# A change to a kernel

A Trainium2 kernel in raw Bass. Each change is traced through the code before it is run; then its result is given, and at the end why.

## The inputs

From the reference program:

~~~python
D_MODEL = 1024
BATCH = 1
SEQ = 512
DEPTH = 1
GRID_W = 64
CTX_LEN = 256
D_MIX = D_MODEL
ML_HEADS = 4
ML_HEAD_DIM = 128
ML_WIDTH = ML_HEADS * ML_HEAD_DIM
HG_HEADS = 4
HG_HEAD_DIM = 128
HG_WIDTH = HG_HEADS * HG_HEAD_DIM
ML_COLS = 4 * ML_WIDTH + 4 * ML_HEADS
HG_COLS = 5 * HG_WIDTH
IN_COLS = ML_COLS + HG_COLS
CONV_W = 3
D_FF = 2816
ML_CHUNK = 64
HG_CHUNK = 32
N_MOD = 6
EPS = 1e-6
F32 = jnp.float32
DEPTH_2 = 2
SB_HEADS = 4
SB_HEAD_DIM = 64
Q_BLOCK = 128
RET_HEADS = 4
RET_QK_DIM = 64
RET_V_DIM = 128
RET_CHUNK = 128
ROPE_BASE = 10000.0
POOL_GROUPS = 4
POOL_GROUP_DIM = 64
POOL_WINDOWS = (2, 4, 8, 16)
N_BRANCHES = 3
SB_W = SB_HEADS * SB_HEAD_DIM
RET_QK_W = RET_HEADS * RET_QK_DIM
RET_V_W = RET_HEADS * RET_V_DIM
POOL_W = POOL_GROUPS * POOL_GROUP_DIM
SPLITS = (SB_W, SB_W, SB_W, RET_QK_W, RET_QK_W, RET_V_W, RET_V_W, POOL_W, N_BRANCHES * D_MODEL)
D_IN = SB_W * 3 + RET_QK_W * 2 + RET_V_W * 2 + POOL_W + N_BRANCHES * D_MODEL
def setup_inputs(seed=0):
    out = dict(first_inputs(seed))
    for name, value in second_inputs(seed + 1).items():
        if name != "x":
            out[name + "_2"] = value
    return out
def setup_inputs(seed=0):
    import zlib
    import numpy as np
    out = dict(_drawn_inputs(seed))
    spreads = {}
    factors = {'mlstm_norm_w': 3.033,
     'hgrn_lb_logits': 8.0,
     'g_ffn1_2': 4.332,
     'pool_scale_2': 23.045,
     'g_ffn2_2': 38.364,
     'g_final_2': 22.72,
     'g_mix_2': 4.499}
    for name, (base, spread) in spreads.items():
        noise = np.random.default_rng([zlib.crc32(name.encode()), seed]).standard_normal(out[name].shape)
        drawn = base * np.exp(spread * noise) if base else spread * noise
        out[name] = __import__('jax').numpy.asarray(drawn.astype(out[name].dtype))
    for name, factor in factors.items():
        out[name] = (out[name] * factor).astype(out[name].dtype)
    return out
~~~

## The kernel

This version passes the check below. Parts that the changes do not touch are left out, as marked.

~~~python
from contextlib import ExitStack
import concourse.bass as bass
import numpy as np
from concourse import mybir
F32 = mybir.dt.float32
F32R = mybir.dt.float32r
U8 = mybir.dt.uint8
ALU = mybir.AluOpType
ACT = mybir.ActivationFunctionType
P = 128
D = 1024
KD = D // P
T = 512
FF = 2816
KF = FF // P
EPS = 1e-6
LAYERS = 2
SLAB = 256
SB_HEADS, SB_DIM = 4, 64
RET_HEADS, RET_DIM = 4, 64
TT = T // P
UP_STEPS = FF // SLAB
# ... lines 23 to 25 left out
PAD = 16
# ... lines 27 to 31 left out
TA = T + CT
TAT = TA // P
GRID = (T // 64, 64)
ML_HEADS, HG_HEADS = 4, 4
# ... lines 36 to 49 left out
OUT1_SLABS = D // SLAB
# ... lines 51 to 56 left out
N_COL = n_col
# ... lines 58 to 75 left out
HG_USE = uses_[0]
OUT1_USE = HG_USE + HG_HEADS
UP1_USE = OUT1_USE + OUT1_SLABS // 2
DOWN1_USE = UP1_USE
BASE_USE = DOWN1_USE + KD // 2
OUT1_AT = 2 + IN1_SLABS
# ... lines 82 to 84 left out
NORMS1 = 4
# ... lines 86 to 91 left out
MIX_SLABS, MIX_USES = 30, 24
SB_USE, FILL_USE, RET_USE, BRANCH_USE = 2, 1, 6, (6, 10)
RET_ORDER = (0, 1, 3, 2)
def build(nc, io):
    with ExitStack() as ctx:
        base = [(nc.sbuf_base + 63) // 64 * 64]
        def place(name, shape, dt, at=None):
            size = int(np.prod(shape[1:])) * (1 if dt == U8 else 4)
            if at is None:
                at = base[0]
                base[0] = (at + size + 63) // 64 * 64
            return nc.alloc_sbuf_tensor_at(name, shape, dt, offset=at)
        def sem(name):
            return ctx.enter_context(nc.semaphore(name))
        x = place("x", [P, KD, T], F32)
        hh = place("hh", [P, KD, T], F32R)
        hl = place("hl", [P, KD, T], F32R)
        raw_at = base[0]
        raw = [place(f"raw{b}", [P, 8, SLAB], F32) for b in range(2)]
        whi = [place(f"whi{b}", [P, 8, SLAB], F32R) for b in range(2)]
        wlo = [place(f"wlo{b}", [P, 8, SLAB], F32R) for b in range(2)]
        modraw = raw + [place(f"modraw{b}", [P, 8, SLAB], F32, raw_at + 4 * 8 * SLAB * b) for b in range(2, 6)]
        arena = base[0]
        TILE = 4 * T
        uh = place("uh", [P, KF, T], F32R)
        ul = place("ul", [P, KF, T], F32R)
        scratch = base[0]
        sil = [place(f"sil{b}", [P, 2, T], F32) for b in range(2)]
        ut = place("ut", [P, 2, T], F32)
        sq = [place(f"sq{b}", [P, T], F32, scratch + b * TILE) for b in range(2)]
        std = place("std", [P, T], F32, scratch + 2 * TILE)
        rstd = place("rstd", [P, T], F32, scratch + 3 * TILE)
        hn = [place(f"hn{b}", [P, T], F32, scratch + (4 + b) * TILE) for b in range(2)]
        ident = place("ident", [P, P], F32)
        ones = place("ones", [P, P], F32)
        eps = place("eps", [P, 1], F32)
        col = place("col", [P, N_COL], F32)
        pad_at = (base[0] + 63) // 64 * 64
# ... lines 130 to 134 left out
        wsc = place("wsc", [P, 3, KD], F32)
# ... lines 136 to 141 left out
        VW = HEAD_DIM + 1
        nought = place("nought", [1, 2 * VW], mybir.dt.bfloat16)
        emt = place("emt", [P, 2, TT, ML_HEADS], F32)
        def tile_at(name, shape, n, dt=F32):
            return place(name, shape, dt, int(arena + n * TILE))
# ... lines 147 to 156 left out
        GI = [tile_at(f"gi{d}", [4, TA], 28.0625 + 1.5 * d) for d in range(2)]
        GF = [tile_at(f"gf{d}", [4, TA], 31.0625 + 1.5 * d) for d in range(2)]
# ... lines 159 to 174 left out
        ym_h = tile_at("ym_h", [P, 4, T], 36, F32R)
        ym_l = tile_at("ym_l", [P, 4, T], 40, F32R)
# ... lines 177 to 197 left out
        yh_h = place("yh_h", [P, HG_HEADS, TA], F32R, scratch)
        yh_l = tile_at("yh_l", [P, HG_HEADS, TA], 30, F32R)
# ... lines 200 to 206 left out
        mrstd = place("mrstd", [P, T], F32, pad_at)
# ... lines 208 to 222 left out
        sp_ = tile_at("sp", [P, LIVE_ALL], 27)
# ... lines 224 to 237 left out
        gates = tile_at("gates", [P, 3, 2, T], 24.5)
        mg = tile_at("mg", [P, 2, T], 8)
# ... lines 240 to 246 stand in the diff
        hi_done, split_done, slab_used = sem("hi_done"), sem("split_done"), sem("slab_used")
        tick, vtick, stick, atick = sem("pool_tick"), sem("dve_tick"), sem("sync_tick"), sem("act_tick")
        pm_free = [sem("pm_free0"), sem("pm_free1")]
        sq_done, sq_added, sq_summed, std_done, rstd_done = sem("sq_done"), sem("sq_added"), sem("sq_summed"), sem("std_done"), sem("rstd_done")
        hn_done, hh_done, hl_done = sem("hn_done"), sem("hh_done"), sem("hl_done")
        hidden_done = sem("hidden_done")
        const_loaded, const_made = sem("const_loaded"), sem("const_made")
        x_loaded, ctx_loaded = sem("x_loaded"), sem("ctx_loaded")
# ... lines 255 to 274 left out
        x_mixed, usilu_done, centred, up_product = sem("x_mixed"), sem("usilu_done"), sem("centred"), sem("up_product")
# ... lines 276 to 279 left out
        z_ready, abs_done, exp_done, ln_done = sem("z_ready"), sem("abs_done"), sem("exp_done"), sem("ln_done")
        sp_done, sp_masked, logw_ready, w_done, w_masked, sb_out = (
            sem("sp_done"), sem("sp_masked"), sem("logw_ready"), sem("w_done"), sem("w_masked"), sem("sb_out"))
        sb_hi = sem("sb_hi")
        win_done, pd_done, pool_out, pool_scaled, pool_hi, pool_done = (
            sem("win_done"), sem("pd_done"), sem("pool_out"), sem("pool_scaled"), sem("pool_hi"), sem("pool_done"))
        s_ready, a_done, ret_out, ret_sq, ret_ss, ret_log, ret_rstd, ret_y = (
            sem("s_ready"), sem("a_done"), sem("ret_out"), sem("ret_sq"), sem("ret_ss"), sem("ret_log"), sem("ret_rstd"),
# ... lines 288 to 294 stand in the diff
            return col[:, COL_AT[name] + at:COL_AT[name] + at + n]
        def mod_col(part, k, ctx_=0):
            return modc[:, KD * part + k, ctx_:ctx_ + 1]
        def live(d, j):
            return slice(P * j, T) if d == 0 else slice(0, P * j + P)
        def ffn_gain(l, f):
# ... lines 301 to 306 stand in the diff
            (r0, r1), (c0, c1) = (((max(0, e - 1), n + min(0, e - 1)) for e, n in zip((tap // 3, tap % 3), GRID)))
            dr, dc = tap // 3 - 1, tap % 3 - 1
            return ap[:, r0:r1, c0:c1], (slice(r0 - dr, r1 - dr), slice(c0 - dc, c1 - dc))
# ... lines 310 to 332 left out
        def ffn_slab(l, f):
            return BASE_SLAB + l * (2 * FFN_SLABS + MIX_SLABS) + f * (FFN_SLABS + MIX_SLABS)
        def ffn_use(l, f):
            return BASE_USE + l * (2 * FFN_USES + MIX_USES) + f * (FFN_USES + MIX_USES)
# ... lines 337 to 348 left out
        def _(sp):
# ... lines 350 to 368 left out
            for i, (name, c0) in enumerate(IN1):
# ... lines 370 to 373 left out
                if name == "gate":
                    src = io["w_in"][0].rearrange("(h k p) n -> h p k n", p=P, h=2)[i - 6][:, :, c0:c0 + P]
                    dst = raw[i % 2][:].rearrange("p k n -> p (k n)")[:, 0:KD // 2 * P].rearrange("p (k n) -> p k n", n=P)
# ... lines 377 to 404 left out
            def ffn(l, f):
# ... lines 406 to 412 left out
                s1 = s0 + 2 * UP_STEPS
                w2v = w2[l].rearrange("(h k p) n -> h p k n", p=P, h=2)
                down_loads(s1, w2v)
            def mix(l):
# ... lines 417 to 423 left out
                with sp.Fori(0, 4) as j:
# ... lines 425 to 430 left out
                    for k0, n, name in ((0, 2, "sb"), (2, 4, "ret"), (6, 2, "pool")):
                        sp.dma_start(raw[1][:, k0:k0 + n, :], slab_view(io[f"w_branch_{name}_2"], l, SLAB * j)).then_inc(raw_loaded[1], 16)
                with sp.Fori(0, 2) as j:
                    for b in range(2):
                        sp.wait_ge(split_done, s0 + 26 + b - 1 + 2 * j)
                        sp.sem_inc(stick, 1)
                        sp.dma_start(raw[b][:], slab_view(io["w_out_2"], l, SLAB * (2 * j + b))).then_inc(raw_loaded[b], 16)
            for l in range(LAYERS):
                ffn(l, 0)
# ... lines 440 to 447 stand in the diff
        def loads_before(l, stage, b):
            n = (BASE_SLAB - 2) // 2 + l * (2 * FFN_SLABS + MIX_SLABS) // 2 + (EXTRA * l if b == 1 else 0)
# ... lines 450 to 455 left out
        def _(pool):
# ... lines 457 to 554 left out
            def up_step(q, j):
                split(UP1_AT + 4 + 2 * j, 0, up_loads + 3 + j)
                hidden_product(q, j)
                split(UP1_AT + 5 + 2 * j, 1, up_loads + 3 + j)
                hidden_low(q, j)
# ... lines 560 to 569 left out
            with pool.Fori(2, KD) as n:
                for b in range(2):
                    split(DOWN1_AT + b + 2 * n, b, down_loads + 1 + n, DOWN_K * P)
            for l in range(LAYERS):
# ... lines 574 to 579 stand in the diff
                    act.wait_ge(sq_added, 8 * n + k - 1)
                nc.scalar.activation(sq[k % 2][:, 0:W], src[:, k, :], ACT.Square).then_inc(sq_done, 1)
        def act_high(k, gain):
            at = bass.ds(k, 1)
            nc.scalar.activation(hh[:, at, :], x[:, at, :], ACT.Copy, scale=col[:, bass.ds(gain + k, 1)]).then_inc(hh_done, 1)
        def act_squares_down(act, n, u1, high=None):
            with act.Fori(0, KD // 2) as j:
                for i in range(2):
                    act.wait_ge(pm_free[i], u1 + 1 + j)
                    if high is not None:
                        act.sem_inc(atick, 1)
                        act_high(2 * j + i, high)
                    act.wait_ge(sq_added, 8 * n + i - 1 + 2 * j)
                    act.sem_inc(atick, 1)
                    nc.scalar.activation(sq[i][:].rearrange("p (o t) -> p o t", o=1), x[:, bass.ds(2 * j + i, 1), :], ACT.Square).then_inc(sq_done, 1)
        def act_root(act, n, W=T, rstd=rstd):
            nc.scalar.preload_act_table_set("natural_log_exp_and_others")
            act.wait_ge(sq_summed, n + 1)
            nc.scalar.activation(rstd[:, 0:W], pa[0][:, 0:W], ACT.Ln, bias=eps[:], scale=1.0 / D).then_inc(std_done, 1)
            act.wait_ge(std_done, n + 1)
            nc.scalar.activation(rstd[:, 0:W], rstd[:, 0:W], ACT.Exp, scale=-0.5).then_inc(rstd_done, 1)
        @block.scalar
        def _(act):
# ... lines 603 to 607 left out
            def norm_h(n, nh, src=x, W=T, hi=hh, shift=None, squares=True):
                if n >= 2:
                    if squares:
                        act_squares(act, n, src, W)
                    act_root(act, n, W)
                for k in range(KD):
                    act.wait_ge(hn_done, 8 * n + k + 1)
                    if shift is None:
                        nc.scalar.activation(hi[:, k, :], hn[k % 2][:, 0:W], ACT.Copy).then_inc(hh_done, 1)
                    else:
                        nc.scalar.activation(hi[:, k, :], hn[k % 2][:, 0:W], ACT.Identity, bias=shift(k)).then_inc(hh_done, 1)
# ... lines 619 to 623 left out
            def first():
# ... lines 625 to 641 left out
                for i in range(4):
# ... lines 643 to 656 left out
                    for t in range(2):
                        act.wait_ge(conv_step, CONV_AT[2 * i + t + 1])
                        dst, w = (mq[:, 2 * i + t, :], T) if i < 2 else (mk[:, 2 * i + t - 4, :], TA)
# ... lines 660 to 678 left out
                for g in range(4):
                    d = g // 2
                    dst = (GI, GF)[g % 2][d]
# ... lines 682 to 767 left out
                for i in range(10, IN1_SLABS):
# ... lines 769 to 775 left out
                    elif name in ("hq", "hg"):
                        dst = hq if name == "hq" else hg
# ... lines 778 to 829 left out
                        head_root(h - 1, pm[0][:, 0, :])
                mod_rest(HG_N - 1)
# ... lines 832 to 841 stand in the diff
                        w = col[:, bass.ds(COL_AT["ffn_conv"] + 2 * KF * 4 + KF * b + i + 2 * j, 1)]
                        if i == 0:
                            act.wait_ge(hidden_done, 2 * j - 1) if not isinstance(j, int) or j > 1 else None
                        else:
                            act.sem_inc(atick, 1)
                        nc.scalar.activation(gated[q][b][:, i, :], up_bank(q, b, i), ACT.Copy, scale=w).then_inc(centred, 1)
# ... lines 848 to 851 left out
                def up_step(q, j):
                    take_centre(q, 0, j)
                    if not isinstance(j, int) or j:
                        hidden_high(1 - q, j - 1)
                    take_centre(q, 1, j)
                    act.wait_ge(conv_step, CONV1 + 16 + 32 * j)
                    nc.scalar.activation(gated[q][0][:], gated[q][0][:], ACT.Silu).then_inc(usilu_done, 1)
                for j in range(3):
                    up_step(j % 2, j)
                with act.Fori(0, (UP_STEPS - 3) // 2) as m:
                    for q in (1, 0):
                        up_step(q, 2 * m + 4 - q)
# ... lines 864 to 887 stand in the diff
                for p in range(2):
                    act.wait_ge(pm_free[p], u0)
                act_root(act, n, rstd=mrstd)
                act.wait_ge(rcol_ready, l + 1)
                nc.scalar.activation(mrcol[:], pa[1][:, 0:TT], ACT.Copy).then_inc(rcol_done, 1)
# ... lines 893 to 958 left out
                for m in range(KD // 2):
                    act.wait_ge(pm_free[m % 2], u0 + BRANCH_USE[m % 2] + 13 + m // 2)
                    for k in (2 * m, 2 * m + 1):
                        act_high(k, ffn_gain(l, 1))
                    for k in (2 * m, 2 * m + 1):
                        act.wait_ge(sq_added, 8 * (n + 1) + k - 1)
                        nc.scalar.activation(sq[k % 2][:], x[:, k, :], ACT.Square).then_inc(sq_done, 1)
            for l in range(LAYERS):
# ... lines 967 to 973 stand in the diff
            if start:
                nc.vector.tensor_copy(acc, sq[0][:, 0:W]).then_inc(sq_added, 1)
            else:
                v.wait_ge(sq_added, done - 1)
                nc.vector.tensor_tensor(acc, acc, sq[i][:, 0:W], ALU.add).then_inc(sq_added, 1)
        def dve_squares(v, n, W=T):
            for k in range(KD):
                dve_square(v, n, k % 2, 8 * n + k + 1, k == 0, W)
        def dve_low(v, n, k, gain):
            v.wait_ge(hh_done, 8 * (n - 1) + 1 + k)
            at = bass.ds(k, 1)
            nc.vector.scalar_tensor_tensor(hl[:, at, :], x[:, at, :], col[:, bass.ds(gain + k, 1)], hh[:, at, :].bitcast(F32),
                                           ALU.mult, ALU.subtract).then_inc(hl_done, 1)
        def dve_down(v, n, s1, add, low=None):
            def pair(j, first):
                for i in range(2):
                    v.wait_ge(slab_used, s1 + 3 + i + 4 * j)
                    add(i, 2 * j + i)
                    if not (first and i == 0):
                        if low is not None:
                            dve_low(v, n, 2 * j + i - 1, low)
                        dve_square(v, n, 1 - i, 8 * n + i + 2 * j, first)
            pair(0, True)
            with v.Fori(1, KD // 2) as j:
                pair(j, False)
            if low is not None:
                dve_low(v, n, KD - 1, low)
                v.sem_inc(hn_done, KD)
            dve_square(v, n, 1, 8 * n + KD)
        def dve_rstd(v, n):
            v.wait_ge(rstd_done, n + 1)
            if n >= 2:
                v.wait_ge(hn_done, 8 * n)
        def dve_norm(v, n, nh, gain, out=None, src=x, W=T, hi=hh, lo=hl, shift=None):
# ... lines 1008 to 1011 left out
            def scaled(k):
                dst = hn[k % 2][:, 0:W] if out is None else out[:, k, :]
# ... lines 1014 to 1031 left out
        def _(v):
# ... lines 1033 to 1280 left out
            def first():
# ... lines 1282 to 1294 left out
                for i, j in enumerate((1, 0)):
                    nc.vector.scalar_tensor_tensor(wsc[:, i, :], modc[:, KD:2 * KD, j], 1.0, cols("norm1", 0, KD), ALU.add, ALU.mult).then_inc(mod_done, 1)
                v.sem_inc(mod_done, 2)
                v.wait_ge(mod_done, 5)
                dve_norm(v, 0, 0, lambda k: wsc[:, 0, k:k + 1], None, cx, CT, ch, cl, lambda k: mod_col(0, k, 1))
                dve_norm(v, 1, 1, lambda k: wsc[:, 1, k:k + 1], shift=lambda k: mod_col(0, k))
                mlstm()
# ... lines 1302 to 1316 stand in the diff
                        for e, tap in enumerate(t_ for t_ in range(9) if t_ != 4):
                            for i in range(2):
                                src, at = tap_views(image(up_bank(q, b, i)), tap)
                                dst = image(gated[q][b][:, i, :])[:, at[0], at[1]]
# ... lines 1321 to 1324 left out
                                w = col[:, bass.ds(COL_AT["ffn_conv"] + 2 * KF * tap + KF * b + i + 2 * j, 1)]
                                nc.vector.scalar_tensor_tensor(dst, src, w, dst, ALU.mult, ALU.add).then_inc(conv_step, 1)
                up_conv(0, 0)
# ... lines 1328 to 1350 stand in the diff
                n = NORMS1 + 3 * l + 2 * f
                dve_rstd(v, n)
# ... lines 1353 to 1359 stand in the diff
                    v.wait_ge(slab_used, s0 + 2 + 2 * j)
                    nc.vector.tensor_tensor(ut[:], pm[1][:], root, ALU.mult).then_inc(pm_free[1], 1)
                    v.wait_ge(pm_free[1], u0 + 1 + j)
                    v.wait_ge(usilu_done, q + 1 + j)
                    nc.vector.tensor_tensor(ut[:], sil[0][:], ut[:], ALU.mult).then_inc(up_product, 1)
                    v.wait_ge(up_product, q + 1 + j)
                    v.sem_inc(vtick, 1)
# ... lines 1367 to 1377 stand in the diff
                    v.wait_ge(pm_free[p], u0)
                nc.vector.memset(wpool[:], 0.0).then_inc(mixc_made, 1)
# ... lines 1380 to 1395 left out
                def fill(i):
# ... lines 1397 to 1402 left out
                    dst = {3: rraw[0][:], 4: rraw[1][:], 7: u[:, :, PAD:], 8: sil[0][:], 9: sil[1][:], 10: gates[:, 0], 11: gates[:, 1], 12: gates[:, 2]}[i]
                    nc.vector.scalar_tensor_tensor(dst, pm[1][:], RET_DIM ** -0.5 if i == 4 else 1.0, root, ALU.mult, ALU.mult).then_inc(pm_free[1], 1)
                def rotate(i):
                    dst = (q_r, k_r)[i]
# ... lines 1407 to 1417 left out
                W = PAD + T
# ... lines 1419 to 1546 left out
                with v.Fori(1, 4) as j:
                    for g in range(3):
                        v.wait_ge(slab_used, s0 + 10 + g + 1 + 4 * j)
                        nc.vector.tensor_tensor(gates[:, g], pm[g % 2][:], root, ALU.mult).then_inc(pm_free[g % 2], 1)
                    merge(j)
                for m in range(KD // 2):
# ... lines 1553 to 1574 stand in the diff
            return nc.tensor.matmul(out, wl, ah, start=False, stop=stop)
        @block.tensor
        def _(pe):
            pe.wait_ge(const_loaded, 16 * 4)
            pe.wait_ge(const_made, 4)
            def norm(n, W=T):
                if n:
# ... lines 1582 to 1587 stand in the diff
                    for i in range(2):
                        c = slice(P * i, P * i + P)
                        last = mm3(pm[use][:, i, :], whi[b][:, k, c], wlo[b][:, k, c], hh[:, k, :], hl[:, k, :], k == 0, k == KD - 1)
                return last
            def slab_t(b, ah, al, use, n):
                for i in range(2):
                    c = slice(P * i, P * i + P)
                    for k in range(KD):
                        last = mm3(pm[use][:, i, :], whi[b][:, k, c], wlo[b][:, k, c], ah[:, k, :], al[:, k, :], k == 0, k == KD - 1)
                return last
            def slab_tok(b, use):
                for t in range(TT):
                    c = slice(P * t, P * t + P)
                    o = pm[use][:, t // 2, SLAB * (t % 2):SLAB * (t % 2) + SLAB]
                    for k in range(KD):
                        nc.tensor.matmul(o, hh[:, k, c], whi[b][:, k, :], start=k == 0, stop=False)
# ... lines 1604 to 1626 stand in the diff
                        pe.wait_ge(pm_free[b], u0 + j)
                        slab_t(b, hh, hl, b, KD).then_inc(slab_used, 1)
                s1, u1 = s0 + 2 * UP_STEPS, u0 + UP_STEPS
                def down(j, first):
                    for b in range(2):
                        for i in range(2):
                            pe.wait_ge(split_done, s1 + 2 * b + i + 1 + 4 * j)
                            if b == 0:
                                pe.wait_ge(pm_free[i], u1 + j)
                            h, o = (a[i][:].rearrange("p k n -> p (k n)") for a in (whi, wlo))
                            for k in range(DOWN_K):
                                if first and i == 0 and (k == 0 or b == 1 and k == DOWN_K - 2):
                                    pe.wait_ge(hidden_done, 1 + hidden - 2 * UP_STEPS + (DOWN_K + 1 if b == 0 else 2 * UP_STEPS - 2 * (k == 0)))
                                c = slice(P * k, P * k + P)
                                last = mm3(pm[i][:, 0, :], h[:, c], o[:, c], uh[:, DOWN_K * b + k, :], ul[:, DOWN_K * b + k, :],
# ... lines 1642 to 1654 stand in the diff
                    for k in range(KD):
                        last = mm3(pa[p][:, CT * i:CT * i + CT], whi[b][:, k, c], wlo[b][:, k, c], ch[:, k, :], cl[:, k, :], k == 0, k == KD - 1)
# ... lines 1657 to 1708 left out
            def mlstm():
# ... lines 1710 to 1752 left out
                def turned(h):
                    pe.wait_ge(ml_unit, h + 1)
                    pe.wait_ge(mb_copied, 2 * min(h + 2, ML_HEADS - 1) + 1)
                    if h:
                        pe.wait_ge(ml_h, h)
                    for t in range(TT):
                        last = nc.tensor.transpose(pa[2][:, P * t:P * t + P], ysum[:, t, :], ident[:])
                    last.then_inc(ml_turned, 1)
# ... lines 1761 to 1858 left out
            def first():
# ... lines 1860 to 1869 left out
                for i in range(11, IN1_SLABS):
                    in1(i)
# ... lines 1872 to 1893 stand in the diff
                    for k in range(KD):
                        if isinstance(j, int) and j == 0 and b == 0:
                            pe.wait_ge(hl_done, 8 * 2 + k + 1)
# ... lines 1897 to 1899 left out
                    last.then_inc(slab_used, 1)
# ... lines 1901 to 1930 left out
            def mix(l):
                s0, u0 = mix_slab(l), mix_use(l)
# ... lines 1933 to 2041 left out
                for m in range(KD // 2):
# ... lines 2043 to 2047 left out
                    else:
                        for k in range(KD):
                            pe.wait_ge(mg_done, 1 + 4 * l + k // 2 + 1)
                            for i in range(2):
                                c = slice(P * i, P * i + P)
                                last = mm3(pm[b][:, i, :], whi[b][:, k, c], wlo[b][:, k, c], mg_h[:, k, :], mg_l[:, k, :], k == 0, k == KD - 1)
                    last.then_inc(slab_used, 1)
            first()
            for l in range(LAYERS):
# ... lines 2057 to 2070 stand in the diff
    j, i = np.meshgrid(np.arange(P), np.arange(P), indexing="xy")
    c["c_trineg"] = -(i >= j).astype(np.float32)
    c["c_onesneg"] = -np.ones((P, P), np.float32)
# ... lines 2074 to 2122 left out
~~~

## The check

Each version is built for the chip and then run in the instruction-level simulator with its race detector on. The run must end, and the outputs must be finite and agree with the reference within bounds. A version can fail by a data race, a semaphore race, a deadlock, NaN or inf, wrong values, a read of memory that it has not written, or a refusal by the build. The simulator fills memory that was never written with NaN and refuses most reads of bytes that still belong to an earlier tile.

## Change 1, to the kernel above

~~~diff
--- before.py
+++ after.py
@@ -240,7 +240,16 @@
         mt = tile_at("mt", [P, 2, T], 10)
         mg_h = tile_at("mg_h", [P, KD, T], 0, F32R)
         mg_l = tile_at("mg_l", [P, KD, T], 36, F32R)
-        uh_f = tile_at("yfin", [P, KD, T], 0)
+        osq = [tile_at(f"osq{i}", [P, T], 12 + i) for i in range(2)]
+        ostd = tile_at("ostd", [P, T], 14)
+        orstd = tile_at("orstd", [P, T], 15)
+        std2 = place("std2", [P, T], F32, scratch + 4 * TILE)
+        epsm = place("epsm", [P, P], F32, pad_at + 2 * TILE)
+        fwg = place("fwg", [P, KD], F32)
+        eps2 = place("eps2", [P, 1], F32)
+        diag = place("diag", [P, KD, P], F32, pad_at)
+        lastsq = [place(f"lastsq{i}", [P, T], F32, scratch + i * TILE) for i in range(2)]
+        ocol = place("ocol", [P, TT], F32)
         pm = [ctx.enter_context(nc.psum_tensor(f"pm{b}", [P, 2, T], F32)) for b in range(2)]
         pa = [ctx.enter_context(nc.psum_tensor(f"pa{b}", [P, T], F32)) for b in range(4)]
         raw_loaded = [sem("raw_loaded0"), sem("raw_loaded1")]
@@ -288,7 +297,10 @@
             sem("ret_y"))
         gr_silu, gr_prod, gr_hi, gr_done = sem("gr_silu"), sem("gr_prod"), sem("gr_hi"), sem("gr_done")
         branch_out, mix_sum, mg_hi, mg_done = sem("branch_out"), sem("mix_sum"), sem("mg_hi"), sem("mg_done")
-        out_tr, out_copied, out_stored = sem("out_tr"), sem("out_copied"), sem("out_stored")
+        out_tr, out_copied, out_stored = sem("out_tr"), [sem(f"out_copied{i}") for i in range(3)], sem("out_stored")
+        first_copied = sem("first_copied")
+        fin_set, fin_made, out_half, x_final = sem("fin_set"), sem("fin_made"), sem("out_half"), sem("x_final")
+        diag_made, tail_sums, tail_log, tail_col = sem("diag_made"), sem("tail_sums"), sem("tail_log"), sem("tail_col")
         GAINS = {"ffn1": COL_AT["g_ffn1"], "mix": COL_AT["g_mix"], "ffn2": COL_AT["g_ffn2"], "final": COL_AT["g_final"],
                  "pool": COL_AT["pool_scale"]}
         def cols(name, at, n=1):
@@ -301,6 +313,13 @@
             return GAINS[f"ffn{f + 1}"] + KD * l
         def next_gain(l, f):
             return GAINS["mix"] + KD * l if f == 0 else ffn_gain(l + 1, 0) if l + 1 < LAYERS else None
+        n_out = NORMS1 + 3 * LAYERS
+        out_bank = [pa[0][:], pa[1][:], pa[2][:], pa[3][:], pm[0][:, 1, :], pm[1][:, 1, :], pm[0][:, 0, :], pm[1][:, 0, :]]
+        OUT_DVE, OUT_ACT = (3, 4, 5, 6, 7), (1, 2)
+        def tokens_of(ap):
+            return ap.rearrange("p (t q) -> p t q", q=P)
+        def out_scale():
+            return ocol[:].rearrange("p (t o) -> p t o", o=1).to_broadcast([P, TT, P])
         def gains(at):
             return lambda k: col[:, at + k:at + k + 1]
         def tap_views(ap, tap):
@@ -440,8 +459,8 @@
                 mix(l)
                 ffn(l, 1)
             ov = io["out"].rearrange("b (t p) (k q) -> p (b t) k q", p=P, q=P)
-            for k in range(KD):
-                sp.wait_ge(out_copied, k + 1)
+            for k, e, n in ((3, 0, 1), (1, 1, 1), (4, 0, 2), (0, 2, 1), (5, 0, 3), (2, 1, 2), (6, 0, 4), (7, 0, 5)):
+                sp.wait_ge(out_copied[e], n)
                 sp.dma_start(ov[:, :, k, :], x[:, k, :].rearrange("p (t q) -> p t q", q=P)).then_inc(out_stored, 16)
             sp.wait_ge(out_stored, 16 * KD)
         EXTRA = 2 * 4
@@ -574,6 +593,9 @@
                 ffn(l, 0)
                 mix(l)
                 ffn(l, 1)
+            pool.wait_ge(tail_col, 1)
+            pool.wait_ge(first_copied, 1)
+            nc.gpsimd.tensor_tensor(tokens_of(x[:, 0, :]), tokens_of(x[:, 0, :]), out_scale(), ALU.mult).then_inc(out_copied[2], 1)
         def act_squares(act, n, src, W):
             for k in range(KD):
                 if 8 * n + k >= 2:
@@ -832,10 +854,22 @@
                 act.wait_ge(pm_free[0], OUT1_USE)
                 head_square(HG_HEADS - 1, hq)
                 head_root(HG_HEADS - 1, pm[0][:, 0, :])
-                act.wait_ge(x_mixed, OUT1_SLABS)
-                for p in range(2):
-                    act.wait_ge(pm_free[p], UP1_USE)
-                norm_h(2, 2, shift=lambda k: mod_col(3, k))
+                nc.scalar.preload_act_table_set("natural_log_exp_and_others")
+                for k in range(KD):
+                    if k % 2:
+                        act.wait_ge(pm_free[k // 2 % 2], OUT1_USE + k // 4 + 1)
+                    else:
+                        act.wait_ge(x_mixed, k // 2 + 1)
+                    act.wait_ge(sq_added, 8 * 2 + k - 1)
+                    nc.scalar.activation(osq[k % 2][:], x[:, k, :], ACT.Square).then_inc(sq_done, 1)
+                act.wait_ge(sq_summed, 3)
+                nc.scalar.activation(orstd[:], pa[0][:], ACT.Ln, bias=eps[:], scale=1.0 / D).then_inc(std_done, 1)
+                act.wait_ge(std_done, 3)
+                act.wait_ge(pm_free[0], UP1_USE)
+                nc.scalar.activation(pm[0][:, 0, :], orstd[:], ACT.Exp, scale=-0.5).then_inc(rstd_done, 1)
+                for k in range(KD):
+                    act.wait_ge(hn_done, 8 * 2 + k + 1)
+                    nc.scalar.activation(hh[:, k, :], pm[1][:, k % 2, :], ACT.Identity, bias=mod_col(3, k)).then_inc(hh_done, 1)
                 def take_centre(q, b, j):
                     act.wait_ge(slab_used, UP1_AT + 1 + b + 2 * j)
                     for i in range(2):
@@ -864,24 +898,51 @@
                 hidden_high((UP_STEPS - 1) % 2, UP_STEPS - 1)
                 for k in range(KD):
                     act.wait_ge(pm_free[k % 4 // 2], DOWN1_USE + 2 * (k // 4) + k % 2 + 1)
-                    act.wait_ge(sq_added, 8 * 3 + k - 1)
-                    nc.scalar.activation(sq[k % 2][:], x[:, k, :], ACT.Square).then_inc(sq_done, 1)
-                act_root(act, 3)
-                n = NORMS1
-                for k in range(KD):
-                    act.wait_ge(hn_done, 8 * (n - 1) + k + 1)
-                    act_high(k, ffn_gain(0, 0))
-                    act.wait_ge(sq_added, 8 * n + k - 1)
-                    nc.scalar.activation(sq[k % 2][:], x[:, k, :], ACT.Square).then_inc(sq_done, 1)
+                    if k == 0:
+                        act.wait_ge(fin_made, 1)
+                    nc.scalar.activation(hh[:, k, :], x[:, k, :], ACT.Copy, scale=fwg[:, k:k + 1]).then_inc(hh_done, 1)
+                    act.wait_ge(sq_added, 8 * 3 + 2 * k - 1)
+                    nc.scalar.activation(sq[0][:], x[:, k, :], ACT.Square).then_inc(sq_done, 1)
+                    act.wait_ge(sq_added, 8 * 3 + 2 * k)
+                    nc.scalar.activation(sq[1][:], x[:, k, :], ACT.Square, scale=cols("final_norm", k)).then_inc(sq_done, 1)
             first()
             def ffn(l, f):
                 s0, u0 = ffn_slab(l, f), ffn_use(l, f)
                 n = NORMS1 + 3 * l + 2 * f
-                act_root(act, n)
+                if l or f:
+                    act_root(act, n)
+                else:
+                    nc.scalar.preload_act_table_set("natural_log_exp_and_others")
+                    act.wait_ge(fin_set, 2)
+                    for i, (dst, bias) in enumerate(((rstd, eps2), (mrstd, eps))):
+                        act.wait_ge(sq_summed, n + i)
+                        nc.scalar.activation(dst[:], pa[1 - i][:], ACT.Ln, bias=bias[:], scale=1.0 / D).then_inc(std_done, 1)
+                        act.wait_ge(std_done, n + i)
+                        nc.scalar.activation(dst[:], dst[:], ACT.Exp, scale=-0.5).then_inc(rstd_done, 1)
                 with act.Fori(0, UP_STEPS) as j:
                     act.wait_ge(pm_free[0], u0 + 1 + j)
                     nc.scalar.activation(sil[0][:], sil[0][:], ACT.Silu).then_inc(usilu_done, 1)
-                act_squares_down(act, n + 1, u0 + UP_STEPS, next_gain(l, f))
+                if next_gain(l, f):
+                    act_squares_down(act, n + 1, u0 + UP_STEPS, next_gain(l, f))
+                    return
+                nc.scalar.preload_act_table_set("natural_log_exp_and_others")
+                for k in range(KD):
+                    act.wait_ge(pm_free[k % 2], u0 + UP_STEPS + 1 + k // 2)
+                    if k == 4:
+                        act.wait_ge(out_tr, 1)
+                        nc.scalar.activation(x[:, 0, :], out_bank[0], ACT.Copy).then_inc(first_copied, 1)
+                    act.wait_ge(sq_added, 8 * n_out + k - 1)
+                    nc.scalar.activation(sq[k % 2][:], x[:, k, :], ACT.Square).then_inc(sq_done, 1)
+                act.wait_ge(tail_sums, 1)
+                nc.scalar.activation(ocol[:], pa[0][:, 0:TT], ACT.Ln, bias=eps[:], scale=1.0 / D).then_inc(tail_log, 1)
+                act.wait_ge(tail_log, 1)
+                nc.scalar.activation(ocol[:], ocol[:], ACT.Exp, scale=-0.5).then_inc(tail_col, 1)
+                act.wait_ge(tail_col, 1)
+                act.wait_ge(out_tr, KD)
+                for k in OUT_ACT:
+                    for t in range(TT):
+                        last = nc.scalar.activation(x[:, k, P * t:P * t + P], out_bank[k][:, P * t:P * t + P], ACT.Copy, scale=ocol[:, t:t + 1])
+                    last.then_inc(out_copied[1], 1)
             def mix(l):
                 s0, u0 = mix_slab(l), mix_use(l)
                 n = NORMS1 + 3 * l + 1
@@ -967,7 +1028,6 @@
                 ffn(l, 0)
                 mix(l)
                 ffn(l, 1)
-            act_root(act, NORMS1 + 3 * LAYERS)
         def dve_square(v, n, i, done, start=False, W=T):
             acc = (std if n else cstd)[:, 0:W]
             v.wait_ge(sq_done, done)
@@ -1302,15 +1362,39 @@
                 hgrn()
                 for i in range(OUT1_SLABS):
                     p = i % 2
-                    v.wait_ge(slab_used, OUT1_AT + i + 1)
                     for t in range(2):
                         k = 2 * i + t
                         if t:
                             v.wait_ge(x_mixed, i + 1)
+                        if t or i < OUT1_SLABS - 1:
+                            v.wait_ge(slab_used, OUT1_AT + i + 1)
+                        else:
+                            v.wait_ge(out_half, 1)
                         nc.vector.scalar_tensor_tensor(x[:, k, :], pm[p][:, t, :], mod_col(2, k), x[:, k, :], ALU.mult, ALU.add).then_inc(
                             pm_free[p] if t else x_mixed, 1)
-                dve_squares(v, 2)
-                dve_norm(v, 2, 2, lambda k: wsc[:, 2, k:k + 1], shift=lambda k: mod_col(3, k))
+                    if i < OUT1_SLABS - 1:
+                        for k in (2 * i, 2 * i + 1):
+                            v.wait_ge(sq_done, 8 * 2 + k + 1)
+                            if k:
+                                v.wait_ge(sq_added, 8 * 2 + k)
+                                nc.vector.tensor_tensor(ostd[:], ostd[:], osq[k % 2][:], ALU.add).then_inc(sq_added, 1)
+                            else:
+                                nc.vector.tensor_copy(ostd[:], osq[0][:]).then_inc(sq_added, 1)
+                v.wait_ge(pm_free[1], UP1_USE)
+                v.wait_ge(rstd_done, 3)
+                v.sem_inc(sq_added, 2)
+                def second_low(k):
+                    v.wait_ge(hh_done, 8 * 2 + k + 1)
+                    nc.vector.scalar_tensor_tensor(hl[:, k, :], pm[1][:, k % 2, :], mod_col(3, k), hh[:, k, :].bitcast(F32), ALU.add, ALU.subtract).then_inc(hl_done, 1)
+                for k in range(KD):
+                    if k >= 2:
+                        v.wait_ge(hl_done, 8 * 2 + k - 1)
+                    nc.vector.scalar_tensor_tensor(pm[1][:, k % 2, :], x[:, k, :], wsc[:, 2, k:k + 1], pm[0][:, 0, :], ALU.mult, ALU.mult).then_inc(hn_done, 1)
+                    if k:
+                        v.wait_ge(hn_done, 8 * 2 + k)
+                        second_low(k - 1)
+                v.wait_ge(hn_done, 8 * 2 + KD)
+                second_low(KD - 1)
                 def up_conv(q, j):
                     for b in range(2):
                         c0 = CONV1 + 16 * b + 32 * j
@@ -1328,23 +1412,30 @@
                 with v.Fori(0, (UP_STEPS - 1) // 2) as m:
                     for q in (1, 0):
                         up_conv(q, 2 * m + 2 - q)
+                nc.vector.memset(epsm[:], EPS).then_inc(fin_set, 1)
+                nc.vector.memset(eps2[:], EPS * EPS).then_inc(fin_set, 1)
+                nc.vector.tensor_tensor(fwg[:], cols("final_norm", 0, KD), cols("g_ffn1", 0, KD), ALU.mult).then_inc(fin_made, 1)
+                def first_low(k):
+                    v.wait_ge(hh_done, 8 * 3 + k + 1)
+                    nc.vector.scalar_tensor_tensor(hl[:, k, :], x[:, k, :], fwg[:, k:k + 1], hh[:, k, :].bitcast(F32), ALU.mult, ALU.subtract).then_inc(hl_done, 1)
+                    for i, acc in enumerate((std, std2)):
+                        v.wait_ge(sq_done, 8 * 3 + 2 * k + i + 1)
+                        if k:
+                            v.wait_ge(sq_added, 8 * 3 + 2 * k + i - 1)
+                            nc.vector.tensor_tensor(acc[:], acc[:], sq[i][:], ALU.add).then_inc(sq_added, 1)
+                        else:
+                            nc.vector.tensor_copy(acc[:], sq[i][:]).then_inc(sq_added, 1)
                 for k in range(KD):
                     i, g = k % 4, k // 4
                     v.wait_ge(slab_used, DOWN1_AT + 8 * g + 4 + i + 1)
                     nc.vector.scalar_tensor_tensor(x[:, k, :], pm[i // 2][:, i % 2, :], mod_col(5, k), x[:, k, :], ALU.mult, ALU.add).then_inc(
                         pm_free[i // 2], 1)
-                    if k:
-                        dve_square(v, 3, (k - 1) % 2, 8 * 3 + k, k == 1)
-                dve_square(v, 3, 1, 8 * 3 + KD)
-                n = NORMS1
-                dve_rstd(v, n - 1)
-                for k in range(KD + 1):
-                    if k < KD:
-                        nc.vector.scalar_tensor_tensor(x[:, k, :], x[:, k, :], cols("final_norm", k), rstd[:], ALU.mult, ALU.mult).then_inc(hn_done, 1)
-                    if k:
-                        dve_low(v, n, k - 1, ffn_gain(0, 0))
-                        dve_square(v, n, (k - 1) % 2, 8 * n + k, k == 1)
-                v.sem_inc(hn_done, KD)
+                    if k == 0:
+                        v.wait_ge(fin_made, 1)
+                    else:
+                        first_low(k - 1)
+                first_low(KD - 1)
+                v.sem_inc(hn_done, 2 * KD)
             first()
             def ffn(l, f):
                 s0, u0 = ffn_slab(l, f), ffn_use(l, f)
@@ -1353,7 +1444,7 @@
                 root = rstd[:].rearrange("p (o t) -> p o t", o=1).to_broadcast([P, 2, T])
                 q = UP_STEPS * (1 + 2 * l + f)
                 d0 = 1 + 2 * q
-                with v.Fori(0, UP_STEPS) as j:
+                def up_step(j):
                     v.wait_ge(hidden_done, d0 + 2 * j)
                     v.wait_ge(slab_used, s0 + 1 + 2 * j)
                     nc.vector.tensor_tensor(sil[0][:], pm[0][:], root, ALU.mult).then_inc(pm_free[0], 1)
@@ -1367,11 +1458,31 @@
                     nc.vector.tensor_copy(uh[:, bass.ds(2 * j, 2), :], ut[:]).then_inc(hidden_done, 1)
                     v.wait_ge(hidden_done, d0 + 1 + 2 * j)
                     nc.vector.tensor_tensor(ul[:, bass.ds(2 * j, 2), :], ut[:], uh[:, bass.ds(2 * j, 2), :].bitcast(F32), ALU.subtract).then_inc(hidden_done, 1)
+                up_step(0)
+                if l == 0 and f == 0:
+                    for k in range(KD):
+                        nc.vector.scalar_tensor_tensor(x[:, k, :], x[:, k, :], cols("final_norm", k), mrstd[:], ALU.mult, ALU.mult).then_inc(x_final, 1)
+                    v.wait_ge(x_final, KD)
+                with v.Fori(1, UP_STEPS) as j:
+                    up_step(j)
                 s1, u1 = s0 + 2 * UP_STEPS, u0 + UP_STEPS
                 def add_half(i, k):
                     xs = x[:, bass.ds(k, 1), :]
                     nc.vector.scalar_tensor_tensor(xs, pm[i][:, 0:1, :], 0.5, xs, ALU.mult, ALU.add).then_inc(pm_free[i], 1)
-                dve_down(v, n + 1, s1, add_half, next_gain(l, f))
+                if next_gain(l, f):
+                    dve_down(v, n + 1, s1, add_half, next_gain(l, f))
+                    return
+                for k in range(KD):
+                    nc.vector.tensor_scalar(diag[:, k, :], ident[:], col[:, GAINS["final"] + k:GAINS["final"] + k + 1], 1.0, ALU.mult, ALU.mult).then_inc(diag_made, 1)
+                for k in range(KD):
+                    v.wait_ge(slab_used, s1 + 3 + k % 2 + 4 * (k // 2))
+                    add_half(k % 2, k)
+                    if 1 <= k < KD - 1:
+                        dve_square(v, n_out, (k - 1) % 2, 8 * n_out + k, k == 1)
+                v.wait_ge(tail_col, 1)
+                for k in OUT_DVE:
+                    v.wait_ge(out_tr, k + 1)
+                    nc.vector.tensor_tensor(tokens_of(x[:, k, :]), tokens_of(out_bank[k]), out_scale(), ALU.mult).then_inc(out_copied[0], 1)
             def mix(l):
                 s0, u0 = mix_slab(l), mix_use(l)
                 for p in range(2):
@@ -1553,22 +1664,18 @@
                     v.wait_ge(slab_used, s0 + 27 + m)
                     xs = x[:, 2 * m:2 * m + 2, :]
                     nc.vector.tensor_tensor(xs, xs, pm[m % 2][:], ALU.add).then_inc(pm_free[m % 2], 1)
+                    if m == KD // 2 - 2:
+                        v.wait_ge(pm_free[0], u0 + MIX_USES - 4)
+                        v.sem_inc(pm_free[0], 4)
                     for k in (2 * m, 2 * m + 1):
                         dve_low(v, n + 1, k, ffn_gain(l, 1))
                     for k in (2 * m, 2 * m + 1):
                         dve_square(v, n + 1, k % 2, 8 * (n + 1) + k + 1, k == 0)
                 v.sem_inc(hn_done, KD)
-                v.wait_ge(pm_free[0], u0 + MIX_USES - 4)
-                v.sem_inc(pm_free[0], 4)
             for l in range(LAYERS):
                 ffn(l, 0)
                 mix(l)
                 ffn(l, 1)
-            n = NORMS1 + 3 * LAYERS
-            dve_norm(v, n, n - 1, gains(GAINS["final"]), out=uh_f)
-            for k in range(KD):
-                v.wait_ge(out_tr, k + 1)
-                nc.vector.tensor_copy(x[:, k, :], pa[k % 4][:]).then_inc(out_copied, 1)
         def mm3(out, wh, wl, ah, al, start, stop):
             nc.tensor.matmul(out, wh, ah, start=start, stop=False)
             nc.tensor.matmul(out, wh, al, start=False, stop=False)
@@ -1582,6 +1689,11 @@
                     pe.wait_ge(std_done, n)
                 pe.wait_ge(sq_added, 8 * n + KD)
                 nc.tensor.matmul(pa[0][:, 0:W], ones[:], (std if n else cstd)[:, 0:W], start=True, stop=True).then_inc(sq_summed, 1)
+            def two_norms():
+                pe.wait_ge(sq_added, 8 * NORMS1 + KD)
+                nc.tensor.matmul(pa[1][:], epsm[:], std[:], start=True, stop=False)
+                nc.tensor.matmul(pa[1][:], ones[:], std2[:], start=False, stop=True).then_inc(sq_summed, 1)
+                nc.tensor.matmul(pa[0][:], ones[:], std[:], start=True, stop=True).then_inc(sq_summed, 1)
             def slab_first(b, use, nh):
                 for k in range(KD):
                     pe.wait_ge(hl_done, 8 * nh + k + 1)
@@ -1604,23 +1716,19 @@
                         nc.tensor.matmul(o, hl[:, k, c], whi[b][:, k, :], start=False, stop=False)
                         last = nc.tensor.matmul(o, hh[:, k, c], wlo[b][:, k, :], start=False, stop=k == KD - 1)
                 return last
-            def ffn_products(s0, u0, nh, hidden, after, own):
-                for k0, k1 in ((0, KD - 2), (KD - 2, KD)):
-                    for b in range(2):
-                        if k0 == 0:
-                            pe.wait_ge(split_done, s0 + b + 1)
-                            pe.wait_ge(pm_free[b], u0)
-                        elif b == 0:
-                            pe.wait_ge(hl_done, 8 * nh + KD)
-                            norm(own)
-                        for k in range(k0, k1):
-                            if k0 == 0 and b == 0:
-                                pe.wait_ge(hl_done, 8 * nh + k + 1)
-                            for i in range(2):
-                                c = slice(P * i, P * i + P)
-                                last = mm3(pm[b][:, i, :], whi[b][:, k, c], wlo[b][:, k, c], hh[:, k, :], hl[:, k, :], k == 0, k == KD - 1)
-                        if k1 == KD:
-                            last.then_inc(slab_used, 1)
+            def turned(k):
+                pe.wait_ge(pm_free[k % 2], ffn_use(LAYERS - 1, 1) + UP_STEPS + k // 2 + 1)
+                for t in range(TT):
+                    last = nc.tensor.matmul(out_bank[k][:, P * t:P * t + P], x[:, k, P * t:P * t + P], diag[:, k, :], start=True, stop=True)
+                last.then_inc(out_tr, 1)
+            def ffn_products(s0, u0, nh, hidden, own, tail):
+                pe.wait_ge(split_done, s0 + 1)
+                pe.wait_ge(pm_free[0], u0)
+                slab_first(0, 0, nh).then_inc(slab_used, 1)
+                own()
+                pe.wait_ge(split_done, s0 + 2)
+                pe.wait_ge(pm_free[1], u0)
+                slab_t(1, hh, hl, 1, KD).then_inc(slab_used, 1)
                 with pe.Fori(1, UP_STEPS) as j:
                     for b in range(2):
                         pe.wait_ge(split_done, s0 + b + 1 + 2 * j)
@@ -1642,13 +1750,30 @@
                                            b == 0 and k == 0, b == 1 and k == DOWN_K - 1)
                             last.then_inc(slab_used, 1)
                 down(0, True)
+                if tail:
+                    pe.wait_ge(diag_made, KD)
+                    for j in range(1, KD // 2):
+                        down(j, False)
+                        turned(2 * j - 2)
+                        turned(2 * j - 1)
+                    turned(KD - 2)
+                    pe.wait_ge(first_copied, 1)
+                    nc.tensor.matmul(pa[0][:, 0:TT], nought[:, 0:P], nought[:, 0:TT], start=True, stop=False)
+                    pe.wait_ge(sq_added, 8 * n_out + KD - 2)
+                    for i, acc in enumerate((std, sq[0], sq[1])):
+                        if i:
+                            pe.wait_ge(sq_done, 8 * n_out + KD - 2 + i)
+                        if i == 2:
+                            turned(KD - 1)
+                        for t in range(TT):
+                            last = nc.tensor.matmul(pa[0][:, t:t + 1], acc[:, P * t:P * t + P], ones[:, 0:1], start=False, stop=i == 2 and t == TT - 1)
+                    last.then_inc(tail_sums, 1)
+                    return
                 with pe.Fori(1, KD // 2) as j:
                     down(j, False)
-                if after is not None:
-                    norm(after)
             def ffn(l, f):
                 n = NORMS1 + 3 * l + 2 * f
-                ffn_products(ffn_slab(l, f), ffn_use(l, f), n - 1, 2 * UP_STEPS * (2 + 2 * l + f), None if next_gain(l, f) else n + 1, n)
+                ffn_products(ffn_slab(l, f), ffn_use(l, f), n - 1, 2 * UP_STEPS * (2 + 2 * l + f), lambda: norm(n) if l or f else two_norms(), l == LAYERS - 1 and f == 1)
             def context_t(b, p):
                 for i in range(2):
                     c = slice(P * i, P * i + P)
@@ -1872,22 +1997,35 @@
                 hgrn()
                 pe.wait_ge(t_done, 1)
                 pe.wait_ge(t_std, HG_HEADS)
+                def mixed(i, k, t):
+                    b, c = i % 2, slice(P * t, P * t + P)
+                    yh, yl_ = (ym_h[:, k], ym_l[:, k]) if k < 4 else (yh_h[:, k - 4, 0:T], yh_l[:, k - 4, 0:T])
+                    return mm3(pm[b][:, t, :], whi[b][:, k, c], wlo[b][:, k, c], yh, yl_, k == 0, k == KD - 1)
                 for i in range(OUT1_SLABS):
                     b = i % 2
                     pe.wait_ge(split_done, OUT1_AT + i + 1)
                     pe.wait_ge(pm_free[b], OUT1_USE + i // 2)
+                    if i == OUT1_SLABS - 1:
+                        for t in range(2):
+                            for k in range(KD):
+                                last = mixed(i, k, t)
+                            last.then_inc(slab_used if t else out_half, 1)
+                        continue
                     for k in range(KD):
                         if i == 0 and k >= 3:
                             pe.wait_ge(t_done, k - 2)
                         for t in range(2):
-                            c = slice(P * t, P * t + P)
-                            yh, yl_ = (ym_h[:, k], ym_l[:, k]) if k < 4 else (yh_h[:, k - 4, 0:T], yh_l[:, k - 4, 0:T])
-                            last = mm3(pm[b][:, t, :], whi[b][:, k, c], wlo[b][:, k, c], yh, yl_, k == 0, k == KD - 1)
+                            last = mixed(i, k, t)
                     last.then_inc(slab_used, 1)
-                norm(2)
+                pe.wait_ge(std_done, 2)
+                pe.wait_ge(sq_added, 8 * 2 + KD - 2)
+                nc.tensor.matmul(pa[0][:], ones[:], ostd[:], start=True, stop=False)
+                for i in range(2):
+                    pe.wait_ge(sq_done, 8 * 2 + KD - 1 + i)
+                    last = nc.tensor.matmul(pa[0][:], ones[:], osq[i][:], start=False, stop=i == 1)
+                last.then_inc(sq_summed, 1)
                 up_products()
                 down_products()
-                norm(3)
             def up_products():
                 def up_slab(q, b, j):
                     pe.wait_ge(split_done, UP1_AT + b + 1 + 2 * j)
@@ -2057,14 +2195,6 @@
                 ffn(l, 0)
                 mix(l)
                 ffn(l, 1)
-            n = NORMS1 + 3 * LAYERS
-            for k in range(KD):
-                pe.wait_ge(hn_done, 8 * n + k + 1)
-                if k >= 4:
-                    pe.wait_ge(out_copied, k - 3)
-                for t in range(TT):
-                    last = nc.tensor.transpose(pa[k % 4][:, P * t:P * t + P], uh_f[:, k, P * t:P * t + P], ident[:])
-                last.then_inc(out_tr, 1)
 def constants():
     c = {}
     c["c_ident"] = np.eye(P, dtype=np.float32)
~~~

### Trace

1. Hunks in order.
- Allocation: `osq`, `ostd`, `orstd` at arena tiles 12-15; `std2` at scratch tile 4; `epsm` at pad_at+4096; `diag` at pad_at; small `fwg`, `eps2`, `ocol`.
- Semaphores: `out_copied` becomes three; nine names are new.
- Helpers: `out_bank` and others. sync: new store order. pool: a last multiply.
- ACT and DVE: norm 2 rewritten through PSUM, norm 3 and 4 merged, new tail.
- DVE mix: `sem_inc(pm_free[0], 4)` moves up.
- PE: `two_norms`, `turned`, `out_half`, sums taken directly from `osq`/`sq`.

2. Norm 2, squares. `sq_added` stands at 16. ACT k=0 waits 15, k=1 16, k=2 17, k=7 22. DVE adds k=0..5 for i=0..2, reaching 22. Does ACT overwrite an unread `osq`? k=6 reuses slot 0 after 21, when k=4 has been added; k=7 reuses slot 1 after 22. PE waits 22, then `sq_done` 23 and 24, and sums `ostd`, `osq0`, `osq1`. All eight squares are counted once. `v.sem_inc(sq_added, 2)` follows `rstd_done` 3, hence PE's wait of 22, and brings the count to 24.

3. Why arena tiles? `yh_h` fills scratch tiles 0-5 (4*768*4 = 12288 bytes), so the old `sq` would damage PE's operand. Tiles 12-15 miss `yh_l` (30-36) and `ym` (36-44). ACT's first write follows `x_mixed` 1, thus the whole i=0 product, which has read every head. Other tenants of tiles 12-15, `uh` apart, are in left-out lines.

4. Last output slab. i=3: PE finishes t=0 and raises `out_half`, then t=1 and `slab_used`. DVE reads pm[1][:,0] while PE writes pm[1][:,1]. Each half is 512 fp32, one 2 KiB bank, so no collision arises. `slab_used` still rises once per slab.

5. Norm 2 scaling. ACT writes pm[0][:,0] after `pm_free[0]` UP1_USE = OUT1_USE+2, two uses (i=0,2). DVE writes pm[1][:,k%2] with in0 `x` in SBUF and in1 in PSUM; `second_low` has one PSUM and one SBUF tensor. The Trainium skill's PSUM page permits at most one PSUM tensor input, and both writes are fp32. At k=2 DVE waits `hl_done` 17, when low 0 has read bank 0, itself after ACT's `hh_done` 17. At k=7 the wait is 22, low 5. While ACT reads bank k%2, DVE reads or writes the other.

6. Can PE's up products hit pm[0] or pm[1] in that window? The first slab waits `hl_done` 17 onward, before the lows end. `up_bank` is left out. If q=0 lies in `pa`, slab q=1 comes after `hl_done` 24 and every PSUM read is finished. The printed lines show no pm use for q=0, so no fault is established; this remains open.

7. Norm 3 merged. `sq_added` 24. ACT k=0 waits 23 and 24; k=1 waits 25 and 26; k=7 waits 37 and 38. DVE i=0 makes 25, i=1 26; for k=1 its own waits are 25 and 26, the previous write of each accumulator. The end is 40 = 8*4+8, which `two_norms` waits for. `hn_done` 24+16 = 40, as before. `hh_done` and `hl_done` reach 32, and `slab_first` waits 25..32. `fwg` is read after `fin_made` by both engines. `epsm` has no direct PE wait. DVE is strict FIFO and waits for the later `fin_made` before producing counts that PE needs, so its write is earlier.

8. Formula: pa[1] = EPS*sum x² + sum (x w)². Divided by D and with EPS² added, its inverse root is the product of both roots. pa[0] gives the first root for `mrstd`. `sq_summed` 4 then 5, `std_done` 4, 5, `rstd_done` 4, 5; DVE waits `rstd_done` 5. The next norm, n=5, waits `std_done` 5 and ACT waits `sq_summed` 6. These agree.

9. Is `std2` lost? scratch+4 tiles is exactly `ut`. DVE writes `ut` only after `slab_used` s0+2, which PE raises after `own()`; `rstd_done` 5 precedes it too. `x` is rewritten after `up_step(0)` with `mrstd` ready, `x_final` 8 is awaited, and the later halves add to the normalised x. `mrstd` is overwritten only in mix.

10. Moved increment: at m=2 pm[0] has had its last mix read; DVE waits u0+20 and adds 4. ACT's m=2 wait is u0+6+13+1 = u0+20, and m=3 needs pm_free[1]. PE's next slab may begin early in pm[0], gated per k by `hl_done`; its mix work at m=3 is already issued and uses pm[1]. No cycle appears.

11. Tail loop. DVE squares 0..5 bring `sq_added` 80 to 86; PE waits 86, then `sq_done` 87 (sq0, k=6) and 88 (sq1, k=7). ACT k=4 waits `out_tr` 1: `turned(0)` follows down(1), which needs only add k=0. DVE k=4 needs down(2), after `turned(1)` with add k=1. This chain goes forward only.

12. Banks. `turned(6)` writes pm[0][:,0] after `pm_free[0]` u1+4, add k=6; `turned(7)` likewise for add k=7. `turned(4)` and `(5)` use the idle second banks. Bank pa[0] is reused for sums only after `first_copied`; the start=True zero matmul covers columns 0..3 of all 128 partitions, then three start=False passes add. In `turned`, four start=True matmuls clear bits, not data, and nothing accumulates between slices. lhsT=x and rhs=diag give x transposed times the gain.

13. Outputs. `ocol` [token, t] is Ln then Exp with `tail_log` between. ACT overwrites x[:,1] and x[:,2] after `out_tr` 8; DVE takes k=3..7 after `out_tr` k+1 and `tail_col`; pool scales x[:,0] in SBUF after `first_copied` and `tail_col`. ACT's copy into x[:,0] follows `turned(0)`'s read. sync waits match each engine's order: DVE 3,4,5,6,7 as 1..5, ACT 1,2, pool 0.

14. `diag` occupies 4096 bytes from pad_at, over `mrstd`, which mix last reads on earlier DVE instructions. PE waits `diag_made` 8. `nought` keeps its own address; its filling is left out. Growth is three 64-byte places.

15. No fault follows from printed lines. The riskiest access is the PSUM scratch of norm 2, closed by `hl_done` for all but the first up slab, whose banks are unprinted. The forecast is a pass.

Verdict before the run: it passes the check (chance of passing: 77 in 100).

### Result

The version passed the check. It also gave the right result on a Trainium2 chip.

## Why change 1 passed

A near version failed with a data race:

~~~text
RaceCondition: Single-core race (core 0)
READ(yh_h_166) without proper synchronization with prior op WRITE(sq0_67) which is Activation instruction #393, but this READ is only synchronized with Activation instructions through #392.
Prior Instruction I-3094 : ACT Activation wait:S[sq_added]>=15 out=[dt.float32@sq0_67_set:[[512, 128], [1, 512]]] in=[dt.float32@x_49_set:[[4096, 128], [1, 512]], 0, 1, 0] func=ActivationFunctionType.Square  update:S[sq_done]++1
[cut]
~~~

From that version to this one:

~~~diff
--- before.py
+++ after.py
@@ -241,4 +241,7 @@
         mg_h = tile_at("mg_h", [P, KD, T], 0, F32R)
         mg_l = tile_at("mg_l", [P, KD, T], 36, F32R)
+        osq = [tile_at(f"osq{i}", [P, T], 12 + i) for i in range(2)]
+        ostd = tile_at("ostd", [P, T], 14)
+        orstd = tile_at("orstd", [P, T], 15)
         std2 = place("std2", [P, T], F32, scratch + 4 * TILE)
         epsm = place("epsm", [P, P], F32, pad_at + 2 * TILE)
@@ -859,10 +862,10 @@
                         act.wait_ge(x_mixed, k // 2 + 1)
                     act.wait_ge(sq_added, 8 * 2 + k - 1)
-                    nc.scalar.activation(sq[k % 2][:], x[:, k, :], ACT.Square).then_inc(sq_done, 1)
+                    nc.scalar.activation(osq[k % 2][:], x[:, k, :], ACT.Square).then_inc(sq_done, 1)
                 act.wait_ge(sq_summed, 3)
-                nc.scalar.activation(rstd[:], pa[0][:], ACT.Ln, bias=eps[:], scale=1.0 / D).then_inc(std_done, 1)
+                nc.scalar.activation(orstd[:], pa[0][:], ACT.Ln, bias=eps[:], scale=1.0 / D).then_inc(std_done, 1)
                 act.wait_ge(std_done, 3)
                 act.wait_ge(pm_free[0], UP1_USE)
-                nc.scalar.activation(pm[0][:, 0, :], rstd[:], ACT.Exp, scale=-0.5).then_inc(rstd_done, 1)
+                nc.scalar.activation(pm[0][:, 0, :], orstd[:], ACT.Exp, scale=-0.5).then_inc(rstd_done, 1)
                 for k in range(KD):
                     act.wait_ge(hn_done, 8 * 2 + k + 1)
@@ -1372,5 +1375,10 @@
                     if i < OUT1_SLABS - 1:
                         for k in (2 * i, 2 * i + 1):
-                            dve_square(v, 2, k % 2, 8 * 2 + k + 1, k == 0)
+                            v.wait_ge(sq_done, 8 * 2 + k + 1)
+                            if k:
+                                v.wait_ge(sq_added, 8 * 2 + k)
+                                nc.vector.tensor_tensor(ostd[:], ostd[:], osq[k % 2][:], ALU.add).then_inc(sq_added, 1)
+                            else:
+                                nc.vector.tensor_copy(ostd[:], osq[0][:]).then_inc(sq_added, 1)
                 v.wait_ge(pm_free[1], UP1_USE)
                 v.wait_ge(rstd_done, 3)
@@ -2012,8 +2020,8 @@
                 pe.wait_ge(std_done, 2)
                 pe.wait_ge(sq_added, 8 * 2 + KD - 2)
-                nc.tensor.matmul(pa[0][:], ones[:], std[:], start=True, stop=False)
+                nc.tensor.matmul(pa[0][:], ones[:], ostd[:], start=True, stop=False)
                 for i in range(2):
                     pe.wait_ge(sq_done, 8 * 2 + KD - 1 + i)
-                    last = nc.tensor.matmul(pa[0][:], ones[:], sq[i][:], start=False, stop=i == 1)
+                    last = nc.tensor.matmul(pa[0][:], ones[:], osq[i][:], start=False, stop=i == 1)
                 last.then_inc(sq_summed, 1)
                 up_products()
~~~

The easiest place to break is the early start of norm 2. ACT now squares `x[:, k, :]` after `act.wait_ge(x_mixed, k // 2 + 1)`, while PE still multiplies later output slabs. Every such slab reads `yh_h[:, k - 4, 0:T]`, placed at `scratch`; `sq[0]` is at `scratch` too, so it covers exactly the 512 columns of head 0 that PE reads (2048 bytes).

The near version wrote `sq[k % 2]` there. Its message names a READ of `yh_h_166` and the WRITE of `sq0_67` by I-3094, waiting `sq_added>=15`, which is the k=0 square. No printed wait makes PE follow that square before slab 1. The printed part of the message does not give the reading instruction; likely it is in slab 1's product. `std`, at scratch tile 2, also overlaps `yh_h`.

The passing version uses `osq` and `ostd` at arena tiles 12-14, clear of `yh_h`, `yh_l` (30-36) and `ym` (36-44). The first square follows `x_mixed` 1, hence all of slab 0.

Before the change, `act.wait_ge(x_mixed, OUT1_SLABS)` and the `pm_free` waits on UP1_USE held ACT back until every slab was read.

The rule comes from the message and the code: bytes under another name need an ordering between reader and writer.

The trace in hindsight. The forecast was right. Step 3 decided it: `yh_h` fills scratch tiles 0-5, so the old `sq` would damage PE's operand. Step 15 nevertheless named the PSUM scratch as the riskiest access.

Step 11 is false in "which needs only add k=0": `down(1)` waits `pe.wait_ge(pm_free[i], u1 + j)` for both i, so adds k=0 and k=1. The chain still runs forward. Step 9 is false in "overwritten only in mix": `diag` at `pad_at` also covers those bytes, as step 14 says.

Steps 3 (tenants of tiles 12-15), 6 (`up_bank` for q=0) and 14 (`nought`'s filling, `mrstd`'s last reads) rested on left-out lines; the pass shows no fault there in the simulator, and the chip result was right.

To carry over. When a change starts a stage before an earlier one has finished, compare the byte ranges of the buffers it writes with every operand the earlier stage still reads under another name.
